# A change to a kernel

A Trainium2 kernel in raw Bass. Each change is traced through the code before it is run; then its result is given, and at the end why.

## The inputs

From the reference program:

~~~python
D_MODEL = 1024
BATCH = 1
SEQ = 256
DEPTH = 2
CHUNK = 64
Q_BLOCK = 128
ROPE_BASE = 10000.0
EPS = 1e-6
MLA_HEADS = 8
MLA_NOPE = 64
MLA_ROPE = 32
MLA_V = 64
MLA_Q_LORA = 256
MLA_KV_LORA = 128
FOX_HEADS = 8
FOX_DIM = 64
RET_HEADS = 4
RET_QK = 256
RET_V = 512
N_GROUPS = 4
EXPERTS_PER_GROUP = 8
N_EXPERTS = N_GROUPS * EXPERTS_PER_GROUP
TOP_K = 2
D_EXPERT = 512
MOE_BLOCK = 128
N_EVEN = (DEPTH + 1) // 2
N_ODD = DEPTH // 2
EVEN_IN = MLA_Q_LORA + MLA_KV_LORA + MLA_ROPE + 3 * FOX_HEADS * FOX_DIM + FOX_HEADS
EVEN_MIX = MLA_HEADS * MLA_V + FOX_HEADS * FOX_DIM
ODD_IN = 2 * RET_HEADS * RET_QK + 2 * RET_HEADS * RET_V
ODD_MIX = RET_HEADS * RET_V
kernel_name = 'hybrid_mla_fox_retention_hmoe'
_drawn_inputs = setup_inputs
def setup_inputs(seed: int = 0) -> dict:
    key = jax.random.key(seed)
    ks = jax.random.split(key, 24)
    nrm = lambda k, shape, fan_in: jax.random.normal(k, shape, jnp.float32) * (fan_in ** -0.5)
    gain = lambda k, shape: 1.0 + 0.02 * jax.random.normal(k, shape, jnp.float32)
    return {
        'x': jax.random.normal(ks[0], (BATCH, SEQ, D_MODEL), jnp.float32),
        'ln_mix_e': gain(ks[1], (N_EVEN, D_MODEL)),
        'w_in_e': nrm(ks[2], (N_EVEN, D_MODEL, EVEN_IN), D_MODEL),
        'ln_q_e': gain(ks[3], (N_EVEN, MLA_Q_LORA)),
        'w_uq_e': nrm(ks[4], (N_EVEN, MLA_Q_LORA, MLA_HEADS * (MLA_NOPE + MLA_ROPE)), MLA_Q_LORA),
        'ln_kv_e': gain(ks[5], (N_EVEN, MLA_KV_LORA)),
        'w_ukv_e': nrm(ks[6], (N_EVEN, MLA_KV_LORA, MLA_HEADS * (MLA_NOPE + MLA_V)), MLA_KV_LORA),
        'b_f_e': 3.0 + 0.5 * jax.random.normal(ks[7], (N_EVEN, FOX_HEADS), jnp.float32),
        'w_out_e': nrm(ks[8], (N_EVEN, EVEN_MIX, D_MODEL), EVEN_MIX),
        'ln_mix_o': gain(ks[9], (N_ODD, D_MODEL)),
        'w_in_o': nrm(ks[10], (N_ODD, D_MODEL, ODD_IN), D_MODEL),
        'w_out_o': nrm(ks[11], (N_ODD, ODD_MIX, D_MODEL), ODD_MIX),
        'ln_ffn': gain(ks[12], (DEPTH, D_MODEL)),
        'w_rg': nrm(ks[13], (DEPTH, D_MODEL, N_GROUPS), D_MODEL),
        'b_rg': 0.01 * jax.random.normal(ks[14], (DEPTH, N_GROUPS), jnp.float32),
        'w_re': nrm(ks[15], (DEPTH, D_MODEL, N_EXPERTS), D_MODEL),
        'b_re': 0.01 * jax.random.normal(ks[16], (DEPTH, N_EXPERTS), jnp.float32),
        'w_gate': nrm(ks[17], (DEPTH, N_EXPERTS, D_MODEL, D_EXPERT), D_MODEL),
        'w_up': nrm(ks[18], (DEPTH, N_EXPERTS, D_MODEL, D_EXPERT), D_MODEL),
        'w_down': nrm(ks[19], (DEPTH, N_EXPERTS, D_EXPERT, D_MODEL), D_EXPERT),
        'ln_f': gain(ks[20], (D_MODEL,)),
    }
def setup_inputs(seed=0):
    import zlib
    import numpy as np
    out = dict(_drawn_inputs(seed))
    spreads = {}
    factors = {'ln_q_e': 3.503, 'ln_f': 8.715, 'b_rg': 3.245, 'b_re': 3.544}
    for name, (base, spread) in spreads.items():
        noise = np.random.default_rng([zlib.crc32(name.encode()), seed]).standard_normal(out[name].shape)
        drawn = base * np.exp(spread * noise) if base else spread * noise
        out[name] = __import__('jax').numpy.asarray(drawn.astype(out[name].dtype))
    for name, factor in factors.items():
        out[name] = (out[name] * factor).astype(out[name].dtype)
    return out
~~~

## The kernel

This version passes the check below. Parts that the changes do not touch are left out, as marked.

~~~python
import concourse.bass as bass
from concourse import mybir
from contextlib import ExitStack
import numpy as np
F32 = mybir.dt.float32
F32R = mybir.dt.float32r
I32 = mybir.dt.int32
ACT = mybir.ActivationFunctionType
ALU = mybir.AluOpType
AX = mybir.AxisListType
P = 128
SEQ = 256
TC = SEQ // P
D = 1024
DC = D // P
# ... lines 16 to 18 left out
QK = NOPE + ROPE
# ... lines 20 to 23 left out
RH, RQK, RV = 4, 256, 512
GROUPS, PER, EXPERTS, DE = 4, 8, 32, 512
NR = GROUPS + EXPERTS
SLOTS = 32
ROUNDS = SEQ // SLOTS
RING = 11
UNIT = 4096
EVEN_UNITS, ODD_UNITS = 7, 16
BODY_UNITS = 3 * PER
# ... lines 33 to 47 left out
    def done(self, name):
        assert self.names[self.next] == name, (name, self.names[self.next])
        self.next += 1
        return 1
    def at(self, name):
        return self.names.index(name) + 1
# ... lines 54 to 87 left out
def build(nc, x_in, ln_mix_e, w_in_e, ln_q_e, w_uq_e, ln_kv_e, w_ukv_e, b_f_e, w_out_e,
# ... lines 89 to 91 left out
    with ctx:
        def sb(name, shape, dt=F32):
            return ctx.enter_context(nc.sbuf_tensor(name, shape, dt))
        def sem(name):
            return ctx.enter_context(nc.semaphore(name))
        base = (nc.sbuf_base + 31) // 32 * 32
        AT_A = RING * UNIT
        NA = 4696
        AT_XN = AT_A + NA
        AT_CONST = AT_XN + TC * D
        AT_SMALL = AT_CONST + 384
# ... lines 103 to 105 left out
        def at(floats, name, shape, dt=F32):
            return nc.alloc_sbuf_tensor_at(name, shape, dt, offset=base + 4 * floats)[tuple(slice(None) for _ in shape)]
        ring = at(0, "ring", [P, RING, UNIT])
        xn = at(AT_XN, "xn", [P, TC, D])
        const = at(AT_CONST, "const", [P, NFIXED])
        small = at(AT_SMALL, "small", [P, 1008])
        def C(name, rows=P):
# ... lines 113 to 148 left out
        gain_o = at(9 * UNIT + 2048, "gain_odd", [P, D])
        vr = at(9 * UNIT + 3072, "vr", [P, TC, RV])
        sg = at(10 * UNIT, "sg", [P, TC, RV])
        yr = at(10 * UNIT + 1024, "yr", [P, TC, RV])
        yh = at(10 * UNIT + 2048, "y_high", [P, TC, 4, P], F32R)
        yl = at(10 * UNIT + 3072, "y_low", [P, TC, 4, P], F32R)
        xg = at(AT_A, "xg", [P, DC, 4 * SLOTS])
        sel = at(AT_A + 1024, "sel", [P, TC, PER, SLOTS])
        gsel = at(AT_A + 1536, "gsel", [P, TC, PER, SLOTS])
        act_g = at(AT_A + 2048, "act_g", [P, P])
        hid = at(AT_A + 2176, "hid", [P, P])
        hidT = at(AT_A + 2304, "hidT", [P, 4, SLOTS])
        ye = at(AT_A + 2432, "ye", [P, D])
        gT = at(AT_A + 3456, "gT", [P, SEQ])
        asg = at(AT_A + 3712, "asg", [P, TC, GROUPS, PER])
        gates = at(AT_A + 3776, "gates", [P, TC, EXPERTS])
        place = at(AT_A + 3840, "place", [P, TC, EXPERTS])
# ... lines 166 to 171 stand in the diff
        ones = cut(1)
        all_ones = ones.broadcast_to([P, P])
# ... lines 174 to 179 left out
        std = cut(2)
        rstd = cut(2)
# ... lines 182 to 204 left out
        mc, more = rt[:, 26:27], rt[0:1, 27:28]
# ... lines 206 to 215 left out
        total = ctx.enter_context(nc.psum_tensor("total", [P, TC, D], F32))
        acc = [total[:, i // 2, (i % 2) * 512:(i % 2 + 1) * 512] for i in range(4)]
        wk = [ctx.enter_context(nc.psum_tensor(f"wk{i}", [P, 512], F32)) for i in range(4)]
# ... lines 219 to 222 left out
        gain_in = [sem(f"gain{b}_loaded") for b in range(2)]
# ... lines 224 to 228 left out
        moe_here = [[sem(f"moe{l}_slot{s}_loaded") for s in range(RING)] for l in range(2)]
# ... lines 230 to 235 left out
        act_s = sem("act_steps")
        dve_s = sem("dve_steps")
# ... lines 238 to 241 left out
        rounds_set = [sem(f"rounds{l}_set") for l in range(2)]
        stored = sem("out_stored")
# ... lines 244 to 250 stand in the diff
        odd_drained = [sem(f"odd_bank{b}_drained") for b in range(4)]
        O = {n: sem(f"o_{n}") for n in ("qT_done", "kT_done", "v_done", "sT_done", "sg_done", "y_done", "yT_done",
                                        "sq_done", "std_done",
                                        "ms_done", "rs_done", "ra_done", "yh_done", "out0", "out1")}
        def norm_steps(e):
            chunks = range(TC)
            transposed = [f"{e}:xT{i}" for i in range(4)]
            if e in ("ffn0", "ffn1"):
                return {"pe": transposed, "dve": [f"{e}:xa0", f"{e}:xn0", f"{e}:xa1", f"{e}:xn1", f"{e}:xT3", f"{e}:rs", f"{e}:lg"],
                        "act": [f"{e}:{s}" for s in ("sb0", "ms0", "sa0", "std0", "sb1", "ms1", "xT0", "xT1", "sa1", "xT2", "std1", "xs0", "xs1")]}
# ... lines 261 to 267 stand in the diff
            drains = [[f"{e}:xT{b}" for b in range(k, 4, 2)] for k in range(2)]
            return {"act": act + drains[0], "dve": dve + drains[1], "pe": transposed}
        N = {e: norm_steps(e) for e in ("mix0", "ffn0", "mix1", "ffn1", "fin")}
# ... lines 271 to 277 left out
        PE = Steps(N["mix0"]["pe"] + ["Z0", "Z1", "QF0", "CQ", "CK", "QF1", "QA0", "QB0", "QA1", "QB1",
# ... lines 279 to 286 left out
        A = Steps(N["mix0"]["act"] + ["exh0", "exh1", "Z0", "Z1", "sq4", "std4", "QF0", "CQ", "kpe", "zabs", "zexp", "zln",
                                      "QF1", "QA0", "QB0", "QA1", "QB1", "KN0", "KN2", "VM0", "QT0", "QT2"]
                  + att_act + N["ffn0"]["act"] + router_act(0) + N["mix1"]["act"] + N["ffn1"]["act"] + router_act(1)
                  + N["fin"]["act"])
# ... lines 291 to 296 left out
        V = Steps(N["mix0"]["dve"] + ["exl0", "exl1", "zlog", "ms4", "cqn", "kpe", "CK", "logf",
                                      "rope0", "rope1", "KN1", "KN3", "VM1", "KF0", "QT1", "QT3"] + att_dve
                  + N["ffn0"]["dve"] + router_dve(0) + N["mix1"]["dve"]
                  + N["ffn1"]["dve"] + router_dve(1) + N["fin"]["dve"])
# ... lines 301 to 320 left out
        MOE_UNITS = GROUPS * BODY_UNITS
# ... lines 322 to 350 left out
        def _(sp):
            x_v = x_in.rearrange("b (c p) d -> p (b c) d", p=P)
            for c in range(TC):
                sp.dma_start(x[:, c, :], x_v[:, c, :]).then_inc(x_in_sem[c], 16)
            sp.dma_start(gain_e[:, :], ln_mix_e[0:1, :].broadcast_to([P, D])).then_inc(first_gain_in, 16)
            sp.dma_start(const[:, :], consts[:, 0:NFIXED]).then_inc(const_in, 16)
            w = w_in_e[0].rearrange("(p c) n -> p c n", c=DC)
            sp.dma_start(z_w[:, :, 0:FQ], w[:, :, 0:FQ]).then_inc(even_here[0], 16)
            sp.dma_start(z_w[:, :, FQ:ZC], w[:, :, FQ + 3 * FW:]).then_inc(even_here[0], 16)
            def load_even(u):
                sp.dma_start(wide(1 + u), w[:, :, FQ + u * FW:FQ + (u + 1) * FW]).then_inc(even_here[1 + u], 16)
            load_even(0)
            sp.dma_start(uq_w, w_uq_e[0].rearrange("(c p) n -> p c n", p=P)).then_inc(even_here[4], 16)
            sp.dma_start(ukv_w, w_ukv_e[0]).then_inc(even_here[4], 16)
            load_even(1)
            load_even(2)
            sp.dma_start(masks[:, :], consts[:, NFIXED:]).then_inc(masks_in, 16)
            wo = w_out_e[0].rearrange("(u c p) n -> u p c n", u=2, c=4)
            sp.wait_ge(pe_s, PE.at("Z1"))
            sp.wait_ge(ready, 5)
            sp.dma_start(tall(EVEN_SLOT[6]), wo[1]).then_inc(even_here[6], 16)
            sp.wait_ge(pe_s, PE.at("QF1"))
            sp.dma_start(tall(EVEN_SLOT[5]), wo[0]).then_inc(even_here[5], 16)
            gate_v = w_gate.rearrange("l e (p c) n -> (l e) p (c n)", c=DC)
            up_v = w_up.rearrange("l e (p c) n -> (l e) p (c n)", c=DC)
# ... lines 376 to 383 stand in the diff
                    sp.wait_ge(moe_used[l], u + 1)
                    load_expert_part(l, u)
                sp.wait_ge(rounds_set[l], 1)
                n = sp.value_load(rounds[0:1, l:l + 1], min_val=1, max_val=ROUNDS)
                with sp.If(n > 1):
                    with sp.Fori(1, n) as r:
                        for u in range(MOE_UNITS):
                            before = u + 1 if u >= RING else unit_used(last_unit(l, moe_slot(l, u)))
                            sp.wait_ge(moe_used[l], r * MOE_UNITS + before)
# ... lines 393 to 395 left out
            for u in (0, 1, 2, 3, 4, 5, 6, 8, 7, 9, 10):
                sp.wait_ge(pe_s, PE.at(left_at[u]))
# ... lines 398 to 401 left out
            def load_odd(j):
# ... lines 403 to 409 left out
                elif kind == "wo":
                    sp.dma_start(tall(s), wo2[h]).then_inc(odd_here[s], 16)
                else:
                    first = 2 * RH * RQK + (RH * RV if kind == "g" else 0)
                    sp.dma_start(wide(s), wi[:, :, h * RV + first:(h + 1) * RV + first]).then_inc(odd_here[s], 16)
            def moe0_left(slot):
                sp.wait_ge(moe_used[0], n0 * MOE_UNITS + unit_used(last_unit(0, slot)))
            moe0_left(9)
            sp.dma_start(gain_o[:, :], ln_mix_o[0:1, :].broadcast_to([P, D])).then_inc(gain_in[0], 16)
            for j in range(4):
                moe0_left(odd_parts(j)[1])
                load_odd(j)
                if j == 0:
                    sp.dma_start(odd[:, :], consts_odd).then_inc(odd_in, 16)
# ... lines 424 to 426 left out
            for j in range(4, ODD_UNITS):
                sp.wait_ge(odd_used, 2 + j - 3)
                load_odd(j)
            for u, used in zip(range(3, RING - 1), (13, 14, 15, 15, 16, 16, 16)):
                sp.wait_ge(odd_used, 2 + used)
                load_expert_part(1, u)
            sp.wait_ge(dve_s, V.at("ffn1:xn1"))
            load_expert_part(1, RING - 1)
            n1 = rest_of_experts(1)
            sp.wait_ge(moe_used[1], n1 * MOE_UNITS + unit_used(last_unit(1, 9)))
            sp.dma_start(gain_o[:, :], ln_f[None, :].broadcast_to([P, D])).then_inc(gain_in[0], 16)
# ... lines 438 to 443 stand in the diff
        def _(pool):
            def bcast(ap, n):
# ... lines 446 to 449 left out
            stage_g = ring[:, 0, DC * ZC:DC * (ZC + 2 * GROUPS)].rearrange("p (l n) -> p l n", l=2)
            stage_e = ring[:, 0, DC * (ZC + 2 * GROUPS):DC * (ZC + 2 * NR)].rearrange("p (l n) -> p l n", l=2)
            pool.dma_start(br[:, 0, 0:GROUPS], bcast(b_rg[0:1, :], GROUPS)).then_inc(small_in, 16)
            pool.dma_start(br[:, 1, 0:GROUPS], bcast(b_rg[1:2, :], GROUPS)).then_inc(small_in, 16)
            pool.dma_start(br[:, 0, GROUPS:], bcast(b_re[0:1, :], EXPERTS)).then_inc(small_in, 16)
            pool.dma_start(br[:, 1, GROUPS:], bcast(b_re[1:2, :], EXPERTS)).then_inc(small_in, 16)
# ... lines 456 to 467 left out
            pool.wait_ge(dve_s, V.at("mix0:xn1"))
            pool.dma_start(gain_e[:, :], bcast(ln_ffn[0:1, :], D)).then_inc(gain_in[1], 16)
# ... lines 470 to 493 left out
            pool.wait_ge(dve_s, V.at("mix1:xn1"))
            pool.dma_start(gain_o[:, :], bcast(ln_ffn[1:2, :], D)).then_inc(gain_in[1], 16)
            gating(1)
        @block.tensor
        def _(pe):
            ident = C("ident")
            def every_eighth(v, k):
                return v.rearrange("p (a b) -> p b a", b=DC)[:, k, :]
            def transposed_norm(e):
                for c in range(TC):
                    pe.wait_ge(dve_s, V.at(f"{e}:xn{c}"))
# ... lines 505 to 513 left out
            def tok(c):
                return slice(c * P, (c + 1) * P)
            def split_project(dst, stat, mov, split=None, pieces=2, n=DC, first=True, last_one=True, passed=None):
                for k in range(n):
# ... lines 518 to 525 left out
                    last = nc.tensor.matmul(dst, sl, mh, start=False, stop=(k == n - 1 and last_one),
                                            skip_group_check=True)
# ... lines 528 to 554 left out
            def feature_major(u, m, bank):
                hi, lo = (shaped(part[s_], UNIT, DC) for s_ in even_parts(u))
                cols = slice(m * P, (m + 1) * P)
# ... lines 558 to 662 left out
            def even_out(u, c, hf, first, n):
                hi, lo = (shaped(part[s_], UNIT, 4) for s_ in even_parts(5 + u))
                cols = slice(hf * 512, (hf + 1) * 512)
# ... lines 666 to 672 left out
            def value_rows(c, quarters):
                hi, lo = (shaped(part[s_], UNIT, DC) for s_ in even_parts(3))
                for k in range(2 * quarters[0], 2 * quarters[-1] + 2):
                    if k % 2 == 0:
                        even_half(3)(k // 2)
                    for n, (st, mv) in enumerate(((exh, hi), (exh, lo), (exl, hi))):
                        last = nc.tensor.matmul(acc[2 if c == 0 else 0][:, :], st[:, k, tok(c)], mv[:, k, :],
                                                start=(k == 0 and n == 0), stop=(k == DC - 1 and n == 2),
                                                skip_group_check=True)
# ... lines 682 to 758 left out
            for k in range(1, 3):
                for c in range(TC):
                    for hf in range(2):
                        even_out(1, c, hf, k, 1)
# ... lines 763 to 765 left out
            def experts(l):
                m = M[l]
                e_ = f"ffn{l}"
                transposed_norm(e_)
                pe.wait_ge(ready, 5)
                for c in range(TC):
# ... lines 772 to 780 stand in the diff
                nc.tensor.matmul(wk[2][:, 0:32], all_ones, a_[0], start=True, stop=False)
                nc.tensor.matmul(wk[2][:, 0:32], all_ones, a_[1], start=False, stop=True).then_inc(pe_s, PE.done(f"ct{l}"))
# ... lines 783 to 785 left out
                keep_running(2)
                for n in ("y_ready", "combined"):
# ... lines 788 to 791 left out
                with pe.Fori(0, nr) as r:
                    for i in range(GROUPS):
                        it = r * GROUPS + i
# ... lines 795 to 808 stand in the diff
                            n_ = it * PER + e
                            quad = e // 4
                            if e % 4 == 0:
                                pe.wait_ge(m["g_copied"], it * 2 + (quad + 1))
                                for half in range(2):
                                    b = wk[2 - half]
                                    for k in range(4):
                                        for c in range(TC):
                                            last = nc.tensor.matmul(
                                                b[:, k * P:(k + 1) * P], every_eighth(xn[:, c, :], 4 * half + k),
                                                sel[:, c, 4 * quad:4 * quad + 4, :].rearrange("p e s -> p (e s)"),
# ... lines 820 to 822 left out
                            def up_or_gate(part):
                                here(3 * e + part)
                                w_ = wide(moe_slot(l, i * BODY_UNITS + 3 * e + part))
                                for k in range(DC):
                                    if part == 0 and e % 4 == 0 and k % 4 == 0:
                                        pe.wait_ge(m[f"xg_copied{k // 4}"], it * 2 + (quad + 1))
# ... lines 829 to 834 left out
                            if e % 4 == 0:
                                pe.wait_ge(m["gsel_ready"], it + 1)
                                for c in range(TC):
                                    last = nc.tensor.matmul(
# ... lines 839 to 845 stand in the diff
                            pe.sem_inc(moe_used[l], 1)
                            here(3 * e + 2)
# ... lines 848 to 853 stand in the diff
                                                            start=(k == 0), stop=(k == 3))
# ... lines 855 to 861 stand in the diff
            pe.sem_inc(odd_used, 2)
            def fill(name, hp):
# ... lines 864 to 866 left out
            def parts(kind, hp):
                j = ODD_ORDER.index((kind, hp))
                hi, lo = (shaped(part[s_], UNIT, 4 if kind == "wo" else DC) for s_ in odd_parts(j))
# ... lines 870 to 874 left out
            def qk(hp, between=None):
                hi, lo, quarter = parts("qk", hp)
                for j, name in enumerate("qk"):
                    b, f = fill(name, hp)
                    for m_ in range(2):
                        if between and (j, m_) == (1, 1):
                            between(hp - 1)
                        cols = slice(j * RQK + m_ * P, j * RQK + (m_ + 1) * P)
# ... lines 883 to 913 left out
            def turn(hp):
# ... lines 915 to 920 left out
            def out_proj(hp):
                hi, lo, quarter = parts("wo", hp)
                for c in range(TC):
                    pe.wait_ge(O["yT_done"], (2 * hp + c + 1))
                    for hf in range(2):
                        cols = slice(hf * 512, (hf + 1) * 512)
# ... lines 927 to 946 left out
        def _(act):
# ... lines 948 to 953 left out
            def preload(function):
                k = warmed[0]
                warmed[0] += 1
                nc.scalar.activation(warm[:, 1 + k:2 + k], warm[:, 0:1], function)
            def root_mean(e, c, junk):
                src = x[:, c, :] if e == "mix0" else total[:, c, :]
# ... lines 960 to 966 left out
            def norm_stats(e, arrived):
                for c in range(TC):
                    arrived(c)
                    root_mean(e, c, xn[:, c, :])
                    root(e, c)
# ... lines 972 to 983 left out
            def high(u_slot, h_slot, n, first, done, pieces=2, which=None):
                for i in range(pieces) if which is None else (which,):
                    if i == 0:
                        first()
                    cols = slice(i * n // pieces, (i + 1) * n // pieces)
# ... lines 989 to 1001 left out
            norm_stats("mix0", lambda c: act.wait_ge(x_in_sem[c], 16))
# ... lines 1003 to 1045 left out
            for c in range(TC):
                for i, name in enumerate(("QA", "QB")):
                    act.wait_ge(pe_s, PE.at(f"{name}{c}"))
                    nc.scalar.activation(q_tok[:, c, i * 384:(i + 1) * 384], wk[banks[f"{name}{c}"]][:, 0:384], ACT.Copy,
                                         scale=QK ** -0.5).then_inc(act_s, A.done(f"{name}{c}"))
# ... lines 1051 to 1078 left out
            for a in range(16):
                if a == 3:
# ... lines 1081 to 1085 left out
                    nc.scalar.activation(vf[:, 0, :], acc[2], ACT.Copy).then_inc(act_s, A.done("VF0"))
# ... lines 1087 to 1096 left out
            def experts(l, arrived):
# ... lines 1098 to 1100 left out
                def upper_squares(c):
                    arrived(c)
                    if c:
                        act.wait_ge(act_s, A.at(f"{e_}:sa0"))
# ... lines 1105 to 1134 left out
                preload(ACT.Silu)
                act.wait_ge(rounds_set[l], 1)
                nr = act.value_load(rounds[0:1, l:l + 1], min_val=1, max_val=ROUNDS)
                with act.Fori(0, nr) as r:
                    for i in range(GROUPS):
                        it = r * GROUPS + i
                        for e in range(PER):
                            n_ = it * PER + e
                            if e % 4 == 0:
                                act.wait_ge(m["gath_ready"], it * 4 + (e // 2 + 1))
                                nc.scalar.activation(xg[:, 0:4, :],
                                                     wk[2][:, :].rearrange("p (c s) -> p c s", c=4), ACT.Copy
                                                     ).then_inc(m["xg_copied0"], 1)
                            act.wait_ge(m["gu_ready"], n_ + 1)
# ... lines 1149 to 1162 stand in the diff
                h_slot, s_ = odd_parts(j)
                def first():
                    here = sum(32 if ODD_ORDER[n][0] == "qk" else 16 for n in range(j % 4, j + 1, 4))
                    act.wait_ge(odd_here[s_], here)
                    if j < 2:
                        act.wait_ge(moe_used[0], nr0 * MOE_UNITS + unit_used(last_unit(0, h_slot)))
                    else:
                        act.wait_ge(odd_used, j + 1)
                high(s_, h_slot, UNIT, first, odd_high, 4)
            odd_high_of(0)
# ... lines 1173 to 1179 stand in the diff
                root_mean("mix1", c, yr[:, :, :].rearrange("p c n -> p (c n)"))
                act.wait_ge(act_s, A.at(f"mix1:sa{c}"))
            nc.scalar.activation(std, ss, ACT.Sqrt, scale=1.0 / D, bias=eps[:, 0:1]
                                 ).then_inc(act_s, A.done("mix1:std"))
            preload(ACT.Silu)
# ... lines 1185 to 1188 left out
            def values(hp):
                for c in range(TC):
                    b, d = got(f"v{c}", hp)
                    act.wait_ge(dve_s, V.at("mix1:rs"))
                    ins = nc.scalar.activation(vr[:, c, :], b[:, :], ACT.Copy, scale=row_r2[:, c:c + 1])
# ... lines 1194 to 1196 left out
            def gate(hp):
                for c in range(TC):
                    b, d = got(f"g{c}", hp)
                    nc.scalar.activation(sg[:, c, :], b[:, :], ACT.Silu, scale=row_r[:, c:c + 1]).then_inc(d, 1)
                    act.wait_ge(d, (odd_use(f"g{c}", hp)[1] + 2))
                    act.sem_inc(O["sg_done"], 1)
            def stats(hp):
# ... lines 1204 to 1208 left out
                nc.scalar.activation(std, ms, ACT.Sqrt).then_inc(O["std_done"], 1)
# ... lines 1210 to 1220 left out
            for h in range(RH):
# ... lines 1222 to 1224 left out
                if h < RH - 1:
                    odd_high_of(4 * h + 5)
                    odd_high_of(4 * h + 6)
                    values(h + 1)
                    odd_high_of(4 * h + 7)
# ... lines 1230 to 1237 stand in the diff
            def link(ins):
                links[0] += 1
                ins.then_inc(chain_v, 1)
                dve.wait_ge(chain_v, links[0])
            tt, ts, stt = nc.vector.tensor_tensor, nc.vector.tensor_scalar, nc.vector.scalar_tensor_tensor
            def norm(e, arrived, gain, gain_loaded, loads=1):
                for c in range(TC):
                    arrived(c)
                    dve.wait_ge(act_s, A.at(f"{e}:std{c}"))
# ... lines 1247 to 1262 stand in the diff
                    nc.vector.tensor_copy(xnT[:, 4:8, c * P:(c + 1) * P],
                                          wk[2 * c + 1][:, :].rearrange("p (k t) -> p k t", k=4)
                                          ).then_inc(dve_s, V.done(f"{e}:xT{2 * c + 1}"))
            def drain(dst, name, src):
                dve.wait_ge(pe_s, PE.at(name))
                nc.vector.tensor_copy(dst, src).then_inc(dve_s, V.done(name))
            def low(u_slot, h_slot, n, highs, done, pieces=2, which=None):
                for i in range(pieces) if which is None else (which,):
                    cols = slice(i * n // pieces, (i + 1) * n // pieces)
                    highs(i)
                    tt(part[u_slot][:, cols], ring[:, u_slot, cols], part[h_slot][:, cols].bitcast(F32), ALU.subtract
                       ).then_inc(done, 1)
            def even_low_of(u, pieces=2, which=None):
                h_slot, u_slot = even_parts(u)
                low(u_slot, h_slot, UNIT, lambda i: dve.wait_ge(even_high, split_before(u) + i + 1), even_low, pieces,
# ... lines 1278 to 1286 left out
            norm("mix0", lambda c: dve.wait_ge(x_in_sem[c], 16), gain_e, first_gain_in)
            drain_xT("mix0")
# ... lines 1289 to 1300 left out
            ts(lat[:, :, 1], lat[:, :, 1], 1.0 / KV_LORA, EPS, ALU.mult, ALU.add).then_inc(dve_s, V.done("ms4"))
# ... lines 1302 to 1331 left out
            stt(logf, zlog, 0.0, zabs, ALU.min, ALU.subtract).then_inc(dve_s, V.done("logf"))
# ... lines 1333 to 1343 left out
            drain(kfT[:, 0:2, :], "KF0", two(acc[0]))
# ... lines 1345 to 1403 left out
            def experts(l, arrived):
                m = M[l]
                e_ = f"ffn{l}"
                for c in range(TC):
                    arrived(c)
                    if c == 0:
                        dve.wait_ge(gain_in[1], 16 * (l + 1))
                    for hf, name in enumerate(("xa", "xn")):
                        if hf:
                            dve.wait_ge(act_s, A.at(f"{e_}:sb{c}"))
                        cols = slice(hf * 512, (hf + 1) * 512)
# ... lines 1415 to 1420 left out
                nc.vector.reciprocal(rstd, std).then_inc(dve_s, V.done(f"{e_}:rs"))
# ... lines 1422 to 1452 left out
                tt(asg, tmp, group_of(oh4), ALU.mult).then_inc(dve_s, V.done(f"asg{l}"))
# ... lines 1454 to 1458 left out
                nc.vector.reciprocal(p1, sg4).then_inc(dve_s, V.done(f"share{l}"))
# ... lines 1460 to 1463 left out
                ts(rounds[0:1, l:l + 1], more, 1.0, None, ALU.add).then_inc(rounds_set[l], 1)
# ... lines 1465 to 1478 left out
                with dve.Fori(0, nr) as r:
                    for i in range(GROUPS):
                        it = r * GROUPS + i
                        dve.wait_ge(m["sel_ready"], it + 1)
                        dve.wait_ge(pool_s, G.at(f"gates{l}"))
                        for c in range(TC):
                            gt = gates[:, c, i * PER:(i + 1) * PER][:, :, None].broadcast_to([P, PER, SLOTS])
                            ins = tt(gsel[:, c], sel[:, c], gt, ALU.mult)
                        ins.then_inc(m["gsel_ready"], 1)
                        for e in range(PER):
                            n_ = it * PER + e
                            if e % 4 == 0:
                                dve.wait_ge(m["gath_ready"], it * 4 + (e // 2 + 2))
# ... lines 1492 to 1497 stand in the diff
                            tt(hid.rearrange("p (c q) -> p q c", c=4), by4(wk[0][:, P:2 * P]), by4(act_g), ALU.mult
                               ).then_inc(m["hid_done"], 1)
                            dve.wait_ge(m["hid_done"], n_ + 2)
                            nc.vector.transpose(hidT.rearrange("p k s -> p (k s)"), hid).then_inc(m["hidT_ready"], 1)
                            if e % 4 == 0:
                                dve.wait_ge(m["g_ready"], it * 2 + (e // 4 + 1))
                                dve.wait_ge(m["combined"], it * 2 + (e // 4 + 1))
# ... lines 1505 to 1514 stand in the diff
                                       ).then_inc(m["place_moved"], 1)
                                    dve.wait_ge(m["place_moved"], r + 1)
                                choose((i + 1) % GROUPS)
                return lambda c: dve.wait_ge(m["combined0" if c == 0 else "combined"], nr * (GROUPS * 2) + c)
            summed = experts(0, lambda c: dve.wait_ge(pe_s, PE.at(f"OUT0:{c}")))
            def odd_low_of(j, which=None):
                h_slot, s_ = odd_parts(j)
                low(s_, h_slot, UNIT, lambda n: dve.wait_ge(odd_high, (4 * j + n + 1)), odd_low, 4, which)
            dve.wait_ge(gain_in[0], 16)
            for c in range(TC):
                summed(c)
                tt(xn[:, c, :], total[:, c, :], gain_o[:, :], ALU.mult).then_inc(dve_s, V.done(f"mix1:xn{c}"))
# ... lines 1527 to 1531 left out
            dve.wait_ge(act_s, A.at("mix1:std"))
            link(nc.vector.reciprocal(row_r, std))
            tt(row_r2, row_r, row_r, ALU.mult).then_inc(dve_s, V.done("mix1:rs"))
# ... lines 1535 to 1542 left out
            def rotate(hp):
                for j, (name, dst) in enumerate((("q", qT), ("k", kT))):
                    b, d = got(name, hp)
                    src = b[:, :].rearrange("p (m t) -> p m t", m=2)
                    tt(ra, src, cosT, ALU.mult).then_inc(O["ra_done"], 1)
                    tt(rb, src, sinT, ALU.mult).then_inc(d, 1)
# ... lines 1549 to 1554 left out
            def decay(hp):
                dec = odd[:, 512 + 384 * hp:512 + 384 * (hp + 1)]
                for s in range(2):
                    b, d = got(f"S{s}", hp)
                    w_ = SEQ - s * P
                    tt(sT[:, s * SEQ:s * SEQ + w_], b[:, 0:w_], dec[:, s * SEQ:s * SEQ + w_], ALU.mult).then_inc(d, 1)
                    dve.wait_ge(d, (odd_use(f"S{s}", hp)[1] + 2))
                    dve.sem_inc(O["sT_done"], 1)
            def finish(hp):
                dve.wait_ge(O["sq_done"], (2 * hp + 2))
                link(tt(ms, ss, row_r2, ALU.mult))
                ts(ms, ms, 1.0 / RV, EPS, ALU.mult, ALU.add).then_inc(O["ms_done"], 1)
                dve.wait_ge(O["std_done"], (hp + 1))
                link(nc.vector.reciprocal(rstd, std))
                tt(rstd, rstd, row_r, ALU.mult).then_inc(O["rs_done"], 1)
                dve.wait_ge(O["rs_done"], (hp + 1))
                for c in range(TC):
                    dve.wait_ge(O["sg_done"], (2 * hp + c + 1))
                    b, d = got(f"O{c}", hp)
                    stt(yr[:, c, :], b[:, :], rstd[:, c:c + 1], sg[:, c, :], ALU.mult, ALU.mult).then_inc(d, 1)
# ... lines 1575 to 1590 left out
            for h in range(RH):
# ... lines 1592 to 1594 left out
                if h < RH - 1:
                    rotate(h + 1)
                    odd_low_of(4 * h + 5)
                    odd_low_of(4 * h + 6)
                    decay(h + 1)
# ... lines 1600 to 1606 stand in the diff
    import concourse.bacc as _bacc
    from concourse.bass_utils import run_bass_kernel_spmd as _run
    nc = _bacc.Bacc("TRN2", target_bir_lowering=False, num_devices=1)
# ... lines 1610 to 1618 left out
~~~

## The check

Each version is built for the chip and then run in the instruction-level simulator with its race detector on. The run must end, and the outputs must be finite and agree with the reference within bounds. A version can fail by a data race, a semaphore race, a deadlock, NaN or inf, wrong values, a read of memory that it has not written, or a refusal by the build. The simulator fills memory that was never written with NaN and refuses most reads of bytes that still belong to an earlier tile. The race detector takes semaphore waits and drains, with what follows from them, as order. Queue order serves between TensorE's matmuls and transposes, except in the row-tile case below; on another engine it does not order a compute instruction's write after an earlier compute instruction's read, whatever the distance. It also counts as data races, when nothing orders them, two engines on one PSUM bank and 32-partition quadrant, reads included; two matmuls from different row tiles of one tiling mode into one bank and quadrant; and two Pool instructions in which different Q7 cores both read or both write the same 16 partitions, the cores being counted from each operand's start partition. A wait on an engine's compute instruction covers its earlier compute instructions. Most reads of SBUF or PSUM bytes last written under another tensor's name are refused, padding included.

## Change 1, to the kernel above

~~~diff
--- before.py
+++ after.py
@@ -166,6 +166,8 @@
         tmp = at(AT_A + 3904, "tmp", [P, TC, GROUPS, PER])
         best = at(AT_A + 3968, "best", [P, 2, TC, GROUPS, PER])
         rest = at(AT_A + 4096, "rest", [P, TC, GROUPS, PER])
+        y_last = at(AT_A + 4160, "y_last", [P, SEQ])
+        g_last = at(AT_A + 4416, "g_last", [P, SEQ])
         cut = Cut(small)
         wr = cut(2 * DC * NR, "p (l c n) -> p l c n", l=2, c=DC)
         br = cut(2 * NR, "p (l n) -> p l n", l=2)
@@ -244,7 +246,7 @@
         def moe_sems(l):
             names = ("sel_ready", "gath_ready", "xg_copied0", "xg_copied1", "gu_ready", "silu_done", "hid_done",
                      "hidT_ready", "y_ready", "y_copied", "g_ready", "g_copied", "combined0",
-                     "combined", "place_moved", "gsel_ready")
+                     "combined", "place_moved", "gsel_ready", "g_last_ready", "g_last_copied", "last_half_here")
             return {n: sem(f"m{l}_{n}") for n in names}
         M = [moe_sems(0), moe_sems(1)]
         odd_filled = [sem(f"odd_bank{b}_filled") for b in range(4)]
@@ -261,7 +263,7 @@
             act = sum([[f"{e}:sa{c}", f"{e}:std{c}"] for c in chunks], [])
             dve = [f"{e}:xn{c}" for c in chunks]
             if e == "fin":
-                return {"act": act, "dve": dve}
+                return {"act": act + ["fin:half1"], "dve": [f"fin:{s}" for s in ("u0", "u1", "r0", "xn0", "r1", "xn1")]}
             if e == "mix1":
                 return {"pe": transposed, "dve": [f"{e}:{s}" for s in ("xn0", "xn1", "xl0", "xl2", "xl1", "xl3", "rs")],
                         "act": [f"{e}:xh{b}" for b in range(4)] + [f"{e}:sa0", f"{e}:sa1", f"{e}:std"]}
@@ -376,8 +378,12 @@
             down_v = w_down.rearrange("l e (p c) n -> (l e) p (c n)", c=4)
             def load_expert_part(l, u):
                 s = moe_slot(l, u)
-                v = (gate_v, up_v, down_v)[u % 3]
-                sp.dma_start(ring[:, s, :], v[l * EXPERTS + u // 3]).then_inc(moe_here[l][s], 16)
+                v = (gate_v, up_v, down_v)[u % 3][l * EXPERTS + u // 3]
+                if u < MOE_UNITS - 1:
+                    sp.dma_start(ring[:, s, :], v).then_inc(moe_here[l][s], 16)
+                else:
+                    sp.dma_start(ring[:, s, 0:UNIT // 2], v[:, 0:UNIT // 2]).then_inc(moe_here[l][s], 16)
+                    sp.dma_start(ring[:, s, UNIT // 2:], v[:, UNIT // 2:]).then_inc(M[l]["last_half_here"], 16)
             def rest_of_experts(l):
                 sp.sem_inc(moe_used[l], RING)
                 for u in range(RING, MOE_UNITS):
@@ -438,6 +444,8 @@
             out_v = out.rearrange("b (c p) d -> p (b c) d", p=P)
             for c in range(TC):
                 sp.wait_ge(dve_s, V.at(f"fin:xn{c}"))
+                if c == 1:
+                    sp.wait_ge(act_s, A.at("fin:half1"))
                 sp.dma_start(out_v[:, c, :], x[:, c, :]).then_inc(stored, 16)
             sp.wait_ge(stored, 32)
         @block.gpsimd
@@ -772,9 +780,9 @@
                     normed(e_, c)
                     last = project(wk[0][:, c * 64:c * 64 + NR], lambda k: xnT[:, k, tok(c)], lambda k: wr[:, l, k, :])
                 last.then_inc(pe_s, PE.done(f"lg{l}"))
-                def keep_running(n):
+                def keep_running(n, b=wk[3]):
                     for _ in range(n):
-                        nc.tensor.matmul(wk[3][:, :], ident, small[:, 0:512], start=True, stop=True)
+                        nc.tensor.matmul(b[:, :], ident, small[:, 0:512], start=True, stop=True)
                 keep_running(3)
                 pe.wait_ge(dve_s, V.at(f"asg{l}"))
                 a_ = [asg[:, c, :, :].rearrange("p g j -> p (g j)") for c in range(TC)]
@@ -795,14 +803,32 @@
                         def here(idx):
                             u = i * BODY_UNITS + idx
                             pe.wait_ge(moe_here[l][moe_slot(l, u)], r * (16 * slot_loads(u)) + 16 * (u // RING + 1))
-                        def combine(quad):
-                            pe.wait_ge(m["y_copied"], (it * PER + 4 * quad) * 2 + 9)
+                        def combine(quad, experts_=4):
+                            pe.wait_ge(m["y_copied"], (it * PER + 4 * quad) * 2 + (1 + 2 * experts_))
                             pe.wait_ge(m["g_copied"], it * 2 + (quad + 2))
+                            rows = slice(0, 32 * experts_)
                             for c in range(TC):
                                 for hf in range(2):
-                                    last = nc.tensor.matmul(acc[2 * c + hf][:, :], gT[:, tok(c)],
-                                                            ye[:, hf * 512:(hf + 1) * 512],
+                                    last = nc.tensor.matmul(acc[2 * c + hf][:, :], gT[rows, tok(c)],
+                                                            ye[rows, hf * 512:(hf + 1) * 512],
                                                             start=False, stop=False, skip_group_check=True)
+                                if experts_ == 4:
+                                    last.then_inc(m["combined0" if c == 0 else "combined"], 1)
+                        def spread_last_gates():
+                            for c in range(TC):
+                                for j in range(4):
+                                    last = nc.tensor.matmul(wk[1][32 * j:32 * j + 32, tok(c)], gsel[:, c, PER - 1, :],
+                                                            ident, start=True, stop=True)
+                            last.then_inc(m["g_last_ready"], 1)
+                        def combine_last():
+                            pe.wait_ge(m["y_copied"], (it * PER + PER) * 2 + 1)
+                            pe.wait_ge(m["g_last_copied"], r + 1)
+                            for c in range(TC):
+                                for j in (0, 2, 1, 3):
+                                    rows = slice(32 * j, 32 * j + 32)
+                                    last = nc.tensor.matmul(
+                                        acc[2 * c + j // 2][:, (j % 2) * 256:(j % 2 + 1) * 256], g_last[rows, tok(c)],
+                                        y_last[rows, :], start=False, stop=False, skip_group_check=True)
                                 last.then_inc(m["combined0" if c == 0 else "combined"], 1)
                         pe.wait_ge(m["sel_ready"], it + 1)
                         for e in range(PER):
@@ -839,7 +865,13 @@
                                         wk[1][:, tok(c)], gsel[:, c, e:e + 4, :].rearrange("p e s -> p (e s)"),
                                         ident, start=True, stop=True)
                                 last.then_inc(m["g_ready"], 1)
+                            final = i == GROUPS - 1 and e == PER - 1
+                            if final:
+                                spread_last_gates()
+                                combine(1, 3)
                             up_or_gate(1).then_inc(m["gu_ready"], 1)
+                            if final:
+                                keep_running(1, wk[2])
                             if e == 4:
                                 combine(0)
                             pe.wait_ge(m["hidT_ready"], n_ + 1)
@@ -848,6 +880,9 @@
                             pe.wait_ge(m["y_copied"], n_ * 2 + 1)
                             wd = tall(moe_slot(l, i * BODY_UNITS + 3 * e + 2))
                             for k in range(4):
+                                if final and k == 2:
+                                    keep_running(1, wk[2])
+                                    pe.wait_ge(m["last_half_here"], r * 16 + 16)
                                 for j in range(4):
                                     last = nc.tensor.matmul(wk[3][32 * j:32 * j + 32, 0:256], hidT[:, k, :],
                                                             wd[:, k, j * 256:(j + 1) * 256],
@@ -855,7 +890,7 @@
                             last.then_inc(m["y_ready"], 1)
                             pe.wait_ge(m["y_ready"], n_ + 2)
                             pe.sem_inc(moe_used[l], 1)
-                        combine(1)
+                        combine(1) if i < GROUPS - 1 else combine_last()
             experts(0)
             transposed_norm("mix1")
             pe.wait_ge(dve_s, V.at("mix1:xl2"))
@@ -1149,14 +1184,21 @@
                             act.wait_ge(m["hid_done"], n_ + 1)
                             nc.scalar.activation(act_g, wk[0][:, 0:P], ACT.Silu
                                                  ).then_inc(m["silu_done"], 1)
+                            final = i == GROUPS - 1 and e == PER - 1
+                            if final:
+                                preload(ACT.Sqrt)
                             act.wait_ge(m["y_ready"], n_ + 2)
                             if e % 4 == 0:
                                 act.wait_ge(m["combined"], it * 2 + (e // 4 + 1))
                             q = slice(32 * (e % 4), 32 * (e % 4) + 32)
-                            for j in range(2):
-                                last = nc.scalar.activation(ye[q, j * 256:(j + 1) * 256],
-                                                            wk[3][32 * j:32 * j + 32, 0:256], ACT.Copy)
-                            last.then_inc(m["y_copied"], 1)
+                            if final:
+                                nc.scalar.activation(y_last[0:64, :], wk[3][0:64, 0:256], ACT.Copy
+                                                     ).then_inc(m["y_copied"], 1)
+                            else:
+                                for j in range(2):
+                                    last = nc.scalar.activation(ye[q, j * 256:(j + 1) * 256],
+                                                                wk[3][32 * j:32 * j + 32, 0:256], ACT.Copy)
+                                last.then_inc(m["y_copied"], 1)
                 return nr, lambda c: act.wait_ge(m["combined0" if c == 0 else "combined"], nr * (GROUPS * 2) + c)
             nr0, summed = experts(0, lambda c: act.wait_ge(pe_s, PE.at(f"OUT0:{c}")))
             def odd_high_of(j):
@@ -1173,7 +1215,6 @@
             for b in range(4):
                 act.sem_inc(odd_drained[b], 1)
             high_xT("mix1")
-            preload(ACT.Sqrt)
             act.wait_ge(dve_s, V.at("mix1:xn1"))
             summed(1)
             for c in range(TC):
@@ -1230,8 +1271,10 @@
                     stats(h + 1)
                     gate(h + 1)
             _, summed = experts(1, lambda c: act.wait_ge(O[f"out{c}"], RH))
-            preload(ACT.Sqrt)
             norm_stats("fin", summed)
+            act.wait_ge(dve_s, V.at("fin:r1"))
+            nc.scalar.activation(x[:, 1, 512:], x[:, 1, 512:], ACT.Copy, scale=rstd[:, 1:2]
+                                 ).then_inc(act_s, A.done("fin:half1"))
         @block.vector
         def _(dve):
             links = [0]
@@ -1247,16 +1290,8 @@
                     link(nc.vector.reciprocal(rstd[:, c:c + 1], std[:, c:c + 1]))
                     if c == 0:
                         dve.wait_ge(gain_loaded, 16 * loads)
-                    if e == "fin":
-                        for hf in range(2):
-                            cols = slice(hf * 512, (hf + 1) * 512)
-                            last = stt(x[:, c, cols], total[:, c, cols], rstd[:, c:c + 1], gain[:, cols],
-                                       ALU.mult, ALU.mult)
-                        last.then_inc(dve_s, V.done(f"{e}:xn{c}"))
-                    else:
-                        src = x[:, c, :] if e == "mix0" else total[:, c, :]
-                        stt(xn[:, c, :], src, rstd[:, c:c + 1], gain[:, :],
-                            ALU.mult, ALU.mult).then_inc(dve_s, V.done(f"{e}:xn{c}"))
+                    stt(xn[:, c, :], x[:, c, :], rstd[:, c:c + 1], gain[:, :],
+                        ALU.mult, ALU.mult).then_inc(dve_s, V.done(f"{e}:xn{c}"))
             def drain_xT(e):
                 for c in range(TC):
                     dve.wait_ge(pe_s, PE.at(f"{e}:xT{2 * c + 1}"))
@@ -1492,6 +1527,10 @@
                                 nc.vector.tensor_copy(xg[:, 4:8, :],
                                                       wk[1][:, :].rearrange("p (c s) -> p c s", c=4)
                                                       ).then_inc(m["xg_copied1"], 1)
+                            final = i == GROUPS - 1 and e == PER - 1
+                            if final:
+                                dve.wait_ge(m["g_last_ready"], r + 1)
+                                nc.vector.tensor_copy(g_last, wk[1][:, 0:SEQ]).then_inc(m["g_last_copied"], 1)
                             dve.wait_ge(m["silu_done"], n_ + 1)
                             dve.wait_ge(m["y_ready"], n_ + 1)
                             by4 = lambda a: a.rearrange("p (q c) -> p q c", c=4)
@@ -1505,10 +1544,13 @@
                                 nc.vector.tensor_copy(gT, wk[1][:, 0:SEQ]).then_inc(m["g_copied"], 1)
                             dve.wait_ge(m["y_ready"], n_ + 2)
                             q = slice(32 * (e % 4), 32 * (e % 4) + 32)
-                            for j in range(2, 4):
-                                last = nc.vector.tensor_copy(ye[q, j * 256:(j + 1) * 256],
-                                                             wk[3][32 * j:32 * j + 32, 0:256])
-                            last.then_inc(m["y_copied"], 1)
+                            if final:
+                                nc.vector.tensor_copy(y_last[64:P, :], wk[3][64:P, 0:256]).then_inc(m["y_copied"], 1)
+                            else:
+                                for j in range(2, 4):
+                                    last = nc.vector.tensor_copy(ye[q, j * 256:(j + 1) * 256],
+                                                                 wk[3][32 * j:32 * j + 32, 0:256])
+                                last.then_inc(m["y_copied"], 1)
                             if e == 5:
                                 if i == GROUPS - 1:
                                     ts(place[:, :, :], place[:, :, :], float(SLOTS), None, ALU.subtract
@@ -1600,7 +1642,17 @@
                     odd_low_of(4 * h + 7)
                     finish(h + 1)
             summed = experts(1, lambda c: dve.wait_ge(O[f"out{c}"], RH))
-            norm("fin", summed, gain_o, gain_in[0], 2)
+            dve.wait_ge(gain_in[0], 32)
+            for c in range(TC):
+                summed(c)
+                tt(x[:, c, :], total[:, c, :], gain_o[:, :], ALU.mult).then_inc(dve_s, V.done(f"fin:u{c}"))
+            for c in range(TC):
+                dve.wait_ge(act_s, A.at(f"fin:std{c}"))
+                nc.vector.reciprocal(rstd[:, c:c + 1], std[:, c:c + 1]).then_inc(dve_s, V.done(f"fin:r{c}"))
+                dve.wait_ge(dve_s, V.at(f"fin:r{c}"))
+                cols = slice(0, 1024 if c == 0 else 512)
+                ts(x[:, c, cols], x[:, c, cols], rstd[:, c:c + 1], None, ALU.mult
+                   ).then_inc(dve_s, V.done(f"fin:xn{c}"))
 _INS = ['x', 'ln_mix_e', 'w_in_e', 'ln_q_e', 'w_uq_e', 'ln_kv_e', 'w_ukv_e', 'b_f_e', 'w_out_e', 'ln_mix_o', 'w_in_o',
         'w_out_o', 'ln_ffn', 'w_rg', 'b_rg', 'w_re', 'b_re', 'w_gate', 'w_up', 'w_down', 'ln_f']
 def kernel(**inputs):
~~~

### Trace

1. Hunks in order.
- SBUF views: `y_last` at AT_A+4160 and `g_last` at AT_A+4416, 256 floats each.
- `moe_sems`: three new names per layer.
- Steps for "fin": `fin:half1` on ACT; u0, u1, r0, xn0, r1, xn1 on DVE.
- SP: the last unit (u = 95) loads in two halves, the second onto `last_half_here`. The output store of c = 1 also waits for `fin:half1`.
- PE: `keep_running` takes a bank; `combine` takes an expert count; `spread_last_gates` writes wk[1]; `combine_last` writes acc from 32-row slices; the last expert gets filler matmuls in wk[2].
- ACT: `preload(ACT.Sqrt)` moves into the loop; the final expert copies rows 0:64 of wk[3] into `y_last`; `fin:half1` is new.
- DVE: `norm` reads only x; the final expert copies wk[1] to `g_last` and rows 64:128 of wk[3] to `y_last`. The final norm multiplies `total` by the gain first, then scales x.

2. Space. `rest` starts at 4096 and holds 2·4·8 = 64 floats, ending at 4160. `y_last` spans 4160..4416 and `g_last` 4416..4672, with `NA = 4696`. Both fit with 24 floats spare.

3. Split load. `down_v` rows are (c n) with 4·1024 floats, so the first half is k = 0, 1 and the second k = 2, 3. PE waits `moe_here` for the first and, at k = 2, `r * 16 + 16` on the new semaphore: 16 in round 0, 32 in round 1. One load per round puts 16 there. The full ring slot is released by `moe_used` after all four k. The counts agree.

4. Does `combine(1, 3)` see experts 4..6? For it = 3 its wait is (24+4)·2+7 = 63. The normal wait before expert 7's copy is n_·2+1 = 31·2+1 = 63, which is all experts up to 30, two copies each. Rows 0:96 of `ye` and `gT` are thus filled. `combine_last` waits (24+8)·2+1 = 65, covering both `y_last` copies.

5. Does `spread_last_gates` overwrite wk[1] while DVE still copies `gT` from it? The `g_copied` wait stands after the spread. However, PE at e = 6 passed `y_copied` ≥ 61, which needs DVE's copy of expert 29, later on DVE than the `gT` copy at e = 4. A wait on an engine's compute instruction covers its earlier compute instructions, so this is closed. The spread outputs are column tiles with all 128 rows of K, so no row tile issue arises there.

6. `g_last` order: DVE waits `g_last_ready` ≥ r+1, copies, and increments `g_last_copied`; PE waits r+1 before its read. In the next round wk[1] is rewritten after that wait. `y_last` rewrite in round 1 stands behind `act.wait_ge(m["combined"], it * 2 + (e // 4 + 1))` at e = 0 and 4, and a like DVE wait. Each closes on a printed line.

7. The two `y_last` copies read wk[3] at once: ACT partitions 0:64, DVE 64:128. These are quadrants 0, 1 against 2, 3, and the Trainium skill's PSUM page says different quadrants of one bank may be accessed together. Closed. The fillers in wk[2] follow the wait on `xg_copied0` made at e = 4, so the bank is free of ACT's read.

8. `combine_last` in numbers, c = 0. j = 0: stationary `g_last[0:32, 0:128]`, moving `y_last[0:32, :]`, K = 32, into acc[0] columns 0:256, all 128 partitions. j = 2: rows 64:96 into acc[1] columns 0:256. j = 1: rows 32:64 into acc[0] columns 256:512. j = 3: rows 96:128 into acc[1] columns 256:512.
The start partitions put them in row tiles 0, 64, 32 and 96 of one tiling mode. Does anything separate j = 0 from j = 1, which share bank acc[0] and all four quadrants? The loop holds no wait; only j = 2, itself in another row tile, lies between. Disjoint columns do not help, since the conflict goes by bank and quadrant. The PSUM page in the Trainium skill says different row tiles may not access one bank at the same time, and measured such writes raising the collision error. Queue order does not serve across row tiles. This is a race, met in layer 0, round 0, i = 3. The pair j = 2, j = 3 on acc[1] repeats it, and c = 1 does so on acc[2] and acc[3].

9. The final norm. DVE now runs `summed(c)` and then `tt(x[:, c, :], total[:, c, :], gain_o...)`. ACT runs `norm_stats("fin", summed)`: `arrived(c)`, then `root_mean` with source `total[:, c, :]`. Both wait for the same count on `combined0` or `combined`. Does one wait for the other? The removed form made DVE wait for `act_s` at std{c} before reading `total`; the new wait on std{c} stands after both multiplies. No printed ACT line waits for `fin:u0`. The left-out body of `root_mean` is unchanged and those names did not exist before. For mix1, ACT has `act.wait_ge(dve_s, V.at("mix1:xn1"))` first; here nothing similar stands. So ACT and DVE read banks acc[0] and acc[1] unordered for c = 0: a second conflict, reads included.

10. The rest of the tail. `ts` and ACT's `half1` write disjoint columns of x, 0:512 and 512: for c = 1. ACT waits `fin:r1`, which follows u1 on DVE. SP waits for both. Step names are consumed in the listed order: u0, u1, r0, xn0, r1, xn1. `preload(ACT.Sqrt)` in the loop is traced once per layer, so its count is unchanged by the move. `norm` dropping its `total` case matters only for "mix0", whose source is x.

11. Weighing. Counts, space and values hold up. Two PSUM conflicts remain, both independent of data. The row tile pair in `combine_last` comes first, in layer 0; the ACT and DVE reads of `total` come at the end. Both are data races, so the forecast is that the race detector stops the version at the row tile writes.

Verdict before the run: it fails with a data race (chance of passing: 4 in 100).

### Result

The version failed with a data race.

~~~text
PsumBankConflict: PSUM bank conflict (core 0): PE WRITE(total) and the earlier PE WRITE(total) both use PSUM bank 0, partitions 0-31, and nothing orders them: the earlier instruction is PE instruction #3336 and engine PE is only synchronized with PE instructions through #3335. PSUM collision: two Tensor Engine matmuls from different row tiles (stationary operands at SBUF partitions 0 and 32, tiling mode 32x128) write the same PSUM bank quadrant (partitions 0-127 and 0-127) without ordering. The PE array runs different row tiles of one tiling mode concurrently; on trn2 this is NRT error 1004 (PSUM_COLLISION) at 4 or more fp32 columns per matmul and silently wrong sums at 1-2 columns.
Prior Instruction I-5700 :  PE Matmult wait:S[m0_g_last_copied]>=R[PE_tmp_5697] out=[dt.float32@total_set:[[2048, 128], [1, 256]]] in=[dt.float32@y_last_110_set:[[256, 32], [1, 256]], dt.float32@g_last_111_set:[[256, 32], [1, 128]]] start_tensor_calc=False stop_tensor_calc=False tile_size=(32, 128) tile_position=(0, 0) 
Current Instruction I-5702 :  PE Matmult out=[dt.float32@total_set+256:[[2048, 128], [1, 256]]] in=[dt.float32@y_last_110_set+8192:[[256, 32], [1, 256]], dt.float32@g_last_111_set+8192:[[256, 32], [1, 128]]] start_tensor_calc=False stop_tensor_calc=False tile_size=(32, 128) tile_position=(32, 0) 
~~~

## Trying a fix

Step 8 found it. I-5700 is `combine_last`'s j = 0 at c = 0 (`tile_position=(0, 0)`), I-5702 its j = 1 (`tile_position=(32, 0)`, `total_set+256`), both bank 0. PE must wait for its own first pair. Step 9's unordered `total` reads are mended too.

~~~diff
--- before.py
+++ after.py
@@ -826,4 +826,7 @@
                             for c in range(TC):
                                 for j in (0, 2, 1, 3):
+                                    if j == 1:
+                                        last.then_inc(m["g_last_ready"], 1)
+                                        pe.wait_ge(m["g_last_ready"], r * 3 + (c + 2))
                                     rows = slice(32 * j, 32 * j + 32)
                                     last = nc.tensor.matmul(
@@ -1272,5 +1275,5 @@
                     gate(h + 1)
             _, summed = experts(1, lambda c: act.wait_ge(O[f"out{c}"], RH))
-            norm_stats("fin", summed)
+            norm_stats("fin", lambda c: (summed(c), act.wait_ge(dve_s, V.at(f"fin:u{c}"))))
             act.wait_ge(dve_s, V.at("fin:r1"))
             nc.scalar.activation(x[:, 1, 512:], x[:, 1, 512:], ACT.Copy, scale=rstd[:, 1:2]
@@ -1530,5 +1533,5 @@
                             final = i == GROUPS - 1 and e == PER - 1
                             if final:
-                                dve.wait_ge(m["g_last_ready"], r + 1)
+                                dve.wait_ge(m["g_last_ready"], r * 3 + 1)
                                 nc.vector.tensor_copy(g_last, wk[1][:, 0:SEQ]).then_inc(m["g_last_copied"], 1)
                             dve.wait_ge(m["silu_done"], n_ + 1)
~~~

The j = 2 increment covers j = 0, so j = 1 and j = 3 start after both. `g_last_ready` now rises three per round: DVE counts the spread at 3r+1, and the later increments follow `g_last_copied`, hence that wait. ACT's `fin:u{c}` wait closes the `total` reads; DVE's two products precede any `fin:std` wait, so no cycle forms. The remaining risk is a fault in left-out lines or in the tail, unreached so far. Chance of passing: 80 in 100.

The patched version passed the check.

The pass shows that it is enough to complete the first pair before j = 1 and j = 3; the patched version was not run on a chip. The patch cures the fault. It gives up overlap between the two pairs of each c, and between the DVE product and ACT's squares of each half of `total`. The ACT hunk was not tested alone, so the pass does not prove that it was needed.

## Why change 1 failed

The rule is in the message and on the Trainium skill's PSUM page: different row tiles of one tiling mode may not write one bank and quadrant together, and disjoint columns do not separate them. Before the change, `combine` took all 128 rows of `gT` and `ye` in each matmul, so no two of its writes to a bank of `total` came from different row tiles, and queue order served.

A chip would be harmed: the page reports error 1004 at 4 or more fp32 columns, and each matmul here writes 256 (not run).

The trace in hindsight. The forecast before the first run was right, and step 8 decided it.

No run settles step 9's second fault: the failing run stopped before the final norm, and the patched version already has the wait on `fin:u{c}`. The ACT side of step 9 also rests on the left-out body of `root_mean`. In the patched version ACT begins its squares for c only after DVE's product for that c, so the two engines stay off the same banks of `total`. Step 3's "One load per round" leans on left-out lines inside the SP round loop.

To carry over. When a matmul is split into row tiles, here of 32 rows, whose operands start at different SBUF partitions, list the bank and quadrants each piece writes, and look for a completion wait or a drain between any two from different row tiles of one tiling mode that share them; disjoint columns and queue order do not suffice.
